# A change to a kernel

A Trainium2 kernel in raw Bass. Each change is traced through the code before it is run; then its result is given, and at the end why.

## The inputs

From the reference program:

~~~python
D_MODEL = 1024
BATCH = 1
SEQ = 512
DEPTH = 2
N_MEM = 256
NORM_EPS = 1e-6
NEG_INF = -1e30
ATTN_BLOCK = 128
LRU_WIDTH = 1024
LRU_BLOCKS = 16
LRU_BLOCK_DIM = LRU_WIDTH // LRU_BLOCKS
CONV_WIDTH = 4
LRU_C = 8.0
LRU_A_MIN = 0.9
LRU_A_MAX = 0.999
DIL_GROUPS = ((128, 1), (512, 4), (2048, 16))
DIL_HEADS = 4
DIL_HEAD_DIM = 128
DIL_WIDTH = DIL_HEADS * DIL_HEAD_DIM
DIL_QKV = len(DIL_GROUPS) * DIL_WIDTH
MEM_HEADS = 4
MEM_HEAD_DIM = 64
MEM_WIDTH = MEM_HEADS * MEM_HEAD_DIM
NSA_HEADS = 16
NSA_KV_GROUPS = 2
NSA_HEADS_PER_GROUP = NSA_HEADS // NSA_KV_GROUPS
NSA_HEAD_DIM = 64
NSA_WIDTH = NSA_HEADS * NSA_HEAD_DIM
NSA_KV = NSA_KV_GROUPS * NSA_HEAD_DIM
CMP_BLOCK = 32
CMP_STRIDE = 16
SLC_BLOCK = 64
SLC_TOP_N = 8
WIN_SIZE = 512
PHI_HIDDEN = 256
SEL_FORCE = 1e6
N_EVEN = (DEPTH + 1) // 2
N_ODD = DEPTH // 2
HAWK_IN_SPLITS = (LRU_WIDTH, LRU_WIDTH, DIL_QKV, DIL_QKV, DIL_QKV, DIL_WIDTH, MEM_WIDTH, MEM_WIDTH)
HAWK_IN = sum(HAWK_IN_SPLITS)
MEM_LEN = 256
def setup_inputs(seed=0):
    out = dict(first_inputs(seed))
    for name, value in second_inputs(seed + 1).items():
        if name != "x":
            out[name + "_2"] = value
    return out
def setup_inputs(seed=0):
    import zlib
    import numpy as np
    out = dict(_drawn_inputs(seed))
    spreads = {}
    factors = {'hawk_norm': 5.693,
     'hawk_gate_a_b': 8.0,
     'hawk_gate_x_b': 8.0,
     'hawk_mem_norm': 8.0,
     'nsa_norm': 7.273,
     'nsa_pe_k': 8.0,
     'nsa_pe_v': 2.949,
     'nsa_mem_norm': 8.0,
     'mem_2': 3.609,
     'lambda_q1_2': 4.649,
     'lambda_k1_2': 4.924,
     'lambda_q2_2': 8.0,
     'lambda_k2_2': 6.804,
     'diff_subln_g_2': 38.924,
     'w_mem_kv_2': 3.529,
     'w_br_mem_2': 3.528,
     'router_bias_2': 6.895}
    for name, (base, spread) in spreads.items():
        noise = np.random.default_rng([zlib.crc32(name.encode()), seed]).standard_normal(out[name].shape)
        drawn = base * np.exp(spread * noise) if base else spread * noise
        out[name] = __import__('jax').numpy.asarray(drawn.astype(out[name].dtype))
    for name, factor in factors.items():
        out[name] = (out[name] * factor).astype(out[name].dtype)
    return out
~~~

## The kernel

This version passes the check below. Parts that the changes do not touch are left out, as marked.

~~~python
import itertools
from collections import namedtuple
from contextlib import ExitStack, contextmanager
import concourse.bass as bass
import numpy as np
from concourse import mybir
F32 = mybir.dt.float32
F32R = mybir.dt.float32r
I32 = mybir.dt.int32
ALU = mybir.AluOpType
ACT = mybir.ActivationFunctionType
AX_X = mybir.AxisListType.X
P = 128
BANK = 512
SEQ = 512
TT = SEQ // P
D = 1024
DK = D // P
N_MEM = 256
MT = N_MEM // P
BIG = 1e30
LRU = 1024
CONV_W = 4
HAWK_COLS = dict(xa=0, za=1024, q=2048, k=3584, v=5120, zb=6656, qm=7168, zm=7424)
DIL_GROUPS, DIL_HEADS, DIL_HD = 3, 4, 128
# ... lines 26 to 29 left out
NSA_HEADS, NSA_GROUPS, NSA_HD = 16, 2, 64
# ... lines 31 to 33 left out
NSA_OUT = 1280
# ... lines 35 to 38 left out
N_EXPERTS, N_EGROUPS, PER_GROUP, D_FF = 16, 4, 4, 512
# ... lines 40 to 52 left out
    ps = ident = columns = w_slots = col = fetched = n_fetched = expert_fetched = router_loaded = None
@contextmanager
def stage(nc, *names):
    sems, every, number = {}, [], next(stages)
    for name in names:
        base, _, n = name.partition("*")
# ... lines 59 to 67 left out
def Tensors(nc):
    with ExitStack() as stack:
        def make(name, shape, dtype=F32):
            t = stack.enter_context(nc.sbuf_tensor(f"{name}_{next(tensors_made)}", shape, dtype))
            places[t.name] = (nc, nc.sbuf_base - 4 * int(np.prod(shape[1:])))
            return t
        yield make
# ... lines 75 to 88 left out
def as_r(ap):
    t = ap.tensor
    if t.name not in rounded_views:
        nc, offset = places[t.name]
        rounded_views[t.name] = nc.alloc_sbuf_tensor_at(f"{t.name}_r", list(t.shape), F32R, offset=offset)
    return bass.AP(rounded_views[t.name], ap.offset, ap.ap)
# ... lines 95 to 97 left out
    return bag(hi=sb(f"{name}_hi", [P, k, n]), lo=sb(f"{name}_lo", [P, k, n]))
def three_passes(pe, out, left, right, start, stop):
    pe.matmul(out, as_r(left[1]), as_r(right[0]), start=start, stop=False)
    pe.matmul(out, as_r(left[0]), as_r(right[1]), start=False, stop=False)
    return pe.matmul(out, as_r(left[0]), as_r(right[0]), start=False, stop=stop)
def split(dve, hi, lo, rounded, at, done):
    dve.tensor_copy(as_r(hi), lo).then_inc(rounded, 1)
    dve.wait_ge(rounded, at)
    dve.tensor_tensor(as_r(lo), lo, as_r(hi).bitcast(F32), ALU.subtract).then_inc(done, 1)
def weight_part(m, slot):
    w = m.w_slots[slot]
    return w[:, 0:4, :], w[:, 4:8, :]
def rows_of(w, k0, ks, col, n):
    return w[k0 * P:(k0 + ks) * P, col:col + n].rearrange("(k p) n -> p k n", p=P)
def fetch_ahead(nc, m, pieces):
    with stage(nc) as (block, s):
        @block.sync
        def _(sp):
            for slot, src in enumerate(pieces):
                sp.dma_start(weight_part(m, slot)[1][:, 0:src.shape[1], 0:src.shape[2]], src).then_inc(m.fetched, 16)
    m.n_fetched += len(pieces)
def take_fetched(sp, m, loaded):
    sp.wait_ge(m.fetched, 16 * m.n_fetched)
    sp.sem_inc(loaded, 16)
def job_pieces(job):
    return [rows_of(job["w"], 4 * slot, 4, job["col"], job["width"]) for slot in range(2)]
def projection(nc, m, xT, jobs, ahead=False, beside=None, angles=None, rider=None):
    ps = m.ps
    Chunk = namedtuple("Chunk", "job c per tile low turn wn read")
    plan, tiles, lows, turns, weighted, read = [], 0, 0, 0, 0, 0
    rider = rider or bag(names=(), dve={}, act={}, act_first=None, pool=None, sync=None)
    def tiles_of(job):
        if job["kind"] in "MG":
            return len(job["parts"])
        return job["width"] // P if job["kind"] == "T" else job.get("ntok", SEQ) // P
# ... lines 133 to 135 left out
    for job in jobs:
        for c in range(job["chunks"]):
            per = tiles_of(job)
            plan.append(Chunk(job, c, per, tiles, lows, turns, weighted, read))
            tiles += per
            if job["kind"] != "G":
                weighted, read = weighted + 1, tiles
            turns += per if job.get("turn") else 0
            lows += sum(has_low(job, j) for j in range(per))
    def bank_of(n, j):
        job = plan[n].job
# ... lines 147 to 153 stand in the diff
        kind, col, w, first_col, toks_of = job["kind"], j * P, job["width"], 0, [j]
        if kind == "M":
# ... lines 156 to 162 stand in the diff
                    cols = slice(col, col + P)
                    mm = three_passes(pe, ps[:, bank:bank + ntok], (hi[:, k, cols], lo[:, k, cols]),
                                      (x.hi[:, row, 0:ntok], x.lo[:, row, 0:ntok]), row == 0, row == DK - 1)
                else:
                    toks, cols = slice(t * P, (t + 1) * P), slice(first_col, first_col + w)
                    mm = three_passes(pe, ps[:, bank + at * w:bank + (at + 1) * w], (x.hi[:, row, toks], x.lo[:, row, toks]),
# ... lines 169 to 175 stand in the diff
            for n, (job, c, per, tile, low, turn, wn, read) in enumerate(plan):
                if job["kind"] == "G":
                    continue
                w = job["width"]
                for slot in range(2):
                    if ahead and n == 0:
                        take_fetched(sp, m, s.weights_loaded[slot])
                        continue
                    if wn and slot == 0:
                        sp.wait_ge(s.slot_read, wn)
                    elif wn:
                        sp.wait_ge(s.tile_ready, read)
                    sp.dma_start(weight_part(m, slot)[1][:, :, 0:w], rows_of(job["w"], 4 * slot, 4, job["col"] + c * w, w)).then_inc(
                        s.weights_loaded[slot], 16)
                if n == 0 and rider.sync:
                    rider.sync(sp, s)
        @block.vector
        def _(dve):
            def take_low(n):
                job, c, per, tile, low, turn, wn, read = plan[n]
                for j in range(per):
                    if has_low(job, j):
                        dve.wait_ge(s.tile_taken, tile + j + 1)
                        low_of = job["low"][j] if job["kind"] == "M" else job["low"]
                        low_of(dve, bank_of(n, j), c, j).then_inc(s.tile_split, 1)
            def take_turned(n):
                job, c, per, tile, low, turn, wn, read = plan[n]
# ... lines 203 to 205 left out
                for j in range(per):
# ... lines 207 to 214 left out
                    if j:
                        low_of_turned(raw, hi, scale, c, j - 1, turn)
                low_of_turned(raw, hi, scale, c, per - 1, turn)
            def low_of_turned(raw, hi, scale, c, j, turn):
# ... lines 219 to 224 stand in the diff
                if beside and n >= beside[0]:
                    dve.wait_ge(s.tile_taken, plan[n - 1].tile)
# ... lines 227 to 238 stand in the diff
                        next(work, None)
                        next(work, None)
                if n:
                    take_turned(n - 1)
            take_low(len(plan) - 1)
            for _ in work:
                pass
            if "last" in rider.dve:
                rider.dve["last"](dve, s)
        @block.tensor
        def _(pe):
            for n, (job, c, per, tile, low, turn, wn, read) in enumerate(plan):
                if n >= 2:
                    pe.wait_ge(s.tile_taken, plan[n - 1].tile)
                    if plan[n - 1].low:
                        pe.wait_ge(s.tile_split, plan[n - 1].low)
                    if plan[n - 1].turn:
                        pe.wait_ge(s.crossed, plan[n - 1].turn)
                if job["kind"] == "G":
                    job["ready"](pe, s)
# ... lines 259 to 266 stand in the diff
                        for i in range(before.per):
                            pe.wait_ge(s.tile_taken, before.tile + i + 1)
                            pe.matmul(bank_of(n - 1, i), m.late.rotate[:, :], before.job["turn"].raw[:, 4 * before.c + i, :],
                                      start=True, stop=True).then_inc(s.rotated, 1)
                mm.then_inc(s.slot_read, 1)
                pe.wait_ge(s.weights_split[1], 2 * wn + 2)
                for j in range(per):
                    products(pe, n, j, 1).then_inc(s.tile_ready, 1)
        @block.scalar
        def _(act):
            def take_turned(n):
                job, c, per, tile, low, turn, wn, read = plan[n]
                if job.get("turn"):
                    for j in range(per):
# ... lines 281 to 286 stand in the diff
                if n:
                    take_turned(n - 1)
                if job["kind"] == "G":
                    job["before"](act, s)
                for j in range(per):
                    act.wait_ge(s.tile_ready, tile + j + 1)
                    job["take"](act, bank_of(n, j), c, j).then_inc(s.tile_taken, 1)
                if n in rider.act:
                    rider.act[n](act, s)
        @block.gpsimd
        def _(pool):
            for n, (job, c, per, tile, low, turn, wn, read) in enumerate(plan):
                if job.get("turn"):
                    for j in range(per):
                        raw = job["turn"].raw[:, 4 * c + j, :]
                        pool.wait_ge(s.rotated, turn + j + 1)
                        pool.tensor_tensor(raw, raw, angles.cos, ALU.mult).then_inc(s.straight, 1)
            if rider.pool:
                rider.pool(pool, s)
def take_T(dst, func=ACT.Copy, first=0, per=4, scale=1.0):
    return lambda act, bank, c, j: act.activation(dst[:, per * c + (first + j), :], bank, func, scale=scale)
def take_N(dst, func=ACT.Copy, width=512):
    return lambda act, bank, c, j: act.activation(
        dst[:, j, c * width:(c + 1) * width], bank, func)
# ... lines 311 to 315 left out
def to_columns(nc, m, src, tiles, dst, gain=None, pair=None):
    n = src.shape[2] // P
    width = tiles * P
    with stage(nc, "turned", "taken", "split") as (block, s):
        @block.tensor
        def _(pe):
            for k in range(n):
                if k >= 8:
                    pe.wait_ge(s.split if pair else s.taken, k - 7)
                for t in range(tiles):
                    mm = pe.transpose(m.ps[:, (k % 8) * BANK + t * P:(k % 8) * BANK + (t + 1) * P],
                                      src[:, t, k * P:(k + 1) * P], m.ident[:, :])
                mm.then_inc(s.turned, 1)
        @block.scalar
        def _(act):
            for k in range(n):
                act.wait_ge(s.turned, k + 1)
                bank = m.ps[:, (k % 8) * BANK:(k % 8) * BANK + width]
                to = as_r(pair.hi[:, k, 0:width]) if pair else dst[k][:, 0:width]
                scale = 1.0 if gain is None else gain[:, k:k + 1]
                act.activation(to, bank, ACT.Copy, scale=scale).then_inc(s.taken, 1)
        if pair:
            @block.vector
            def _(dve):
                for k in range(n):
                    dve.wait_ge(s.taken, k + 1)
                    bank = m.ps[:, (k % 8) * BANK:(k % 8) * BANK + width]
                    dve.scalar_tensor_tensor(out=as_r(pair.lo[:, k, 0:width]), in0=bank,
                                             scalar=1.0 if gain is None else gain[:, k:k + 1],
                                             in1=as_r(pair.hi[:, k, 0:width]).bitcast(F32), op0=ALU.mult, op1=ALU.subtract).then_inc(s.split, 1)
# ... lines 346 to 352 left out
def layer_norm_rows(nc, m, x, gain, shift, fetch=None):
    with Tensors(nc) as sb, stage(nc, "row_loaded", "totalled", "averaged", "centred", "squared", "shifted",
# ... lines 355 to 367 left out
        def _(sp):
            sp.dma_start(g[:, :], gain.partition_broadcast(P)).then_inc(s.row_loaded, 16)
            sp.dma_start(b[:, :], shift.partition_broadcast(P)).then_inc(s.row_loaded, 16)
            if fetch:
                fetch(sp)
        @block.scalar
        def _(act):
            for t in range(TT):
                act.activation(scratch[:, t, :], x[:, t, :], ACT.Copy, accum_out=sums[:, t:t + 1]).then_inc(s.totalled, 1)
            for t in range(TT):
                act.wait_ge(s.averaged, 2)
                act.activation(squared[:, t, :], x[:, t, :], ACT.Square, bias=minus_mean[:, t:t + 1],
                               accum_out=squares[:, t:t + 1]).then_inc(s.squared, 1)
            act.wait_ge(s.shifted, 1)
            act.activation(root[:, :], var[:, :], ACT.Sqrt).then_inc(s.rooted, 1)
        @block.vector
        def _(dve):
            dve.wait_ge(s.totalled, TT)
            dve.tensor_scalar(mean[:, :], sums[:, :], 1.0 / D, None, ALU.mult).then_inc(s.averaged, 1)
            dve.tensor_scalar(minus_mean[:, :], sums[:, :], -1.0 / D, None, ALU.mult).then_inc(s.averaged, 1)
            dve.wait_ge(s.averaged, 2)
            dve.wait_ge(s.row_loaded, 32)
            for t in range(TT):
                dve.scalar_tensor_tensor(out=scratch[:, t, :], in0=x[:, t, :], scalar=mean[:, t:t + 1], in1=g[:, :],
                                         op0=ALU.subtract, op1=ALU.mult).then_inc(s.centred, 1)
            dve.wait_ge(s.squared, TT)
            dve.tensor_scalar(var[:, :], squares[:, :], 1.0 / D, LN_EPS, ALU.mult, ALU.add).then_inc(s.shifted, 1)
# ... lines 395 to 406 left out
def output_pieces(w):
    return [rows_of(w, k0, ks, 0, 512) for k0, ks in pieces_of(w.shape[0] // P)[:2]]
def output_product(nc, m, yT, w, x, rescale=1.0, ahead=False, rider=None):
    K = len(yT)
# ... lines 411 to 417 stand in the diff
            if rider.sync:
# ... lines 419 to 425 stand in the diff
                src = rows_of(w, k0, ks, n * 512, 512)
                sp.dma_start(weight_part(m, q % 2)[1][:, 0:ks, :], src).then_inc(s.weights_loaded[q % 2], 16)
        @block.tensor
# ... lines 429 to 449 stand in the diff
            done = 0
            def add(n):
                for t in range(TT):
                    dve.wait_ge(s.read, TT * ((n + 1) * per_half - 1) + t + 1)
                    cols = x[:, t, n * 512:(n + 1) * 512]
                    bank = 4 * n + t
# ... lines 456 to 469 stand in the diff
                    rider.dve[q](dve, s)
            add(1)
def running(values):
    return [0] + list(itertools.accumulate(values))
def unit_counts(units):
    return bag(pieces=running(len(u["pieces"]) for u in units),
# ... lines 476 to 478 left out
               products=running(u.get("products") is not None for u in units),
# ... lines 480 to 482 left out
def piece(mms, at, n, col, stat=0, parts=1, ready=None):
    return bag(mms=mms, at=at, n=n, col=col, stat=stat, parts=parts, ready=ready)
def unit(kind, pieces, chunks, closes=True, scales=True, mixes=False, **more):
    return dict(more, kind=kind, pieces=pieces, chunks=chunks, closes=closes, scales=scales, mixes=mixes)
def column_attention(nc, m, units, n_sets, lag, n_buf, n_slots, mode, tables=None, finish_by="dve", minus_lam=None,
                     zero_rows=(), zeros=None):
    ps = m.ps
# ... lines 490 to 493 left out
    width = 1280
# ... lines 495 to 497 left out
    with Tensors(nc) as sb, stage(nc, "scores_ready", "scanned", "spread_found", "exp_done", "factors_done", "weighed", "scaled",
# ... lines 499 to 501 left out
        for _ in range(n_buf + 2 - 6):
# ... lines 503 to 534 left out
        def _(sp):
            for rows in zero_rows:
                sp.dma_start(rows.rearrange("(b p) d -> p b d", p=P),
                             zeros[:, :].unsqueeze(1).broadcast_to([P, MAX_BLOCKS, D])).then_inc(s.cleared, 16)
            if zero_rows:
                sp.wait_ge(s.cleared, 16 * len(zero_rows))
        @block.tensor
        def _(pe):
# ... lines 543 to 568 left out
            def product(k):
# ... lines 570 to 580 left out
                products = u["products"](by_key[k % 2], cmp_keys)
# ... lines 582 to 593 left out
        def _(dve):
            count = 0
            def link(ins):
                nonlocal count
                count += 1
                ins.then_inc(s.step, 1)
# ... lines 600 to 658 left out
                        dve.tensor_tensor(w_, w_, u["gate"], ALU.mult).then_inc(s.weighed, 1)
# ... lines 660 to 671 left out
                        dve.tensor_copy(key_place(k, c), ps[:, c["at"]:c["at"] + c["n"]]).then_inc(s.copied_dve, 1)
# ... lines 673 to 688 left out
        def _(act):
            def exponent(k):
                u = units[k]
                slot = k % n_slots
                if u["kind"] == "plain":
                    wait_room(act, k)
                for n, p in enumerate(u["pieces"]):
# ... lines 696 to 701 left out
                    else:
                        for i in range(p.parts):
                            at = p.stat + i
                            ins = act.activation(part(p, e(k, p), i), part(p, score_ap(p), i), ACT.Exp,
# ... lines 706 to 731 left out
        def _(pool):
# ... lines 733 to 740 left out
            def scale(k):
                u = units[k]
                w = wt[:, k % n_slots, :]
                for n, p in enumerate(u["pieces"]):
                    if u["kind"] == "cmp":
                        blocks = e(k, p).rearrange("p (a n) -> p a n", n=32)
                        ins = pool.tensor_tensor(blocks, blocks, w.unsqueeze(2).broadcast_to([P, 16, 32]), ALU.mult)
# ... lines 748 to 790 left out
    per = P // hd
# ... lines 792 to 804 left out
def gated_by(yT, first=0):
# ... lines 806 to 825 left out
    K = LRU // P
# ... lines 827 to 876 left out
        def product(pe, bank, j):
            c = 2 * p + j // 2
            return pe.matmul(bank, blocks[j % 2][:, c, :], xc[:, c, :], start=True, stop=True)
# ... lines 880 to 886 left out
        return dict(kind="G", chunks=1, width=BANK, parts=range(4), ready=ready, product=product, before=before, take=take)
# ... lines 888 to 935 left out
        xT = columns_pair(sb, "hawk_xT", DK, SEQ)
        lruT = sb("lru_T", [P, DK, SEQ])
        w = a["hawk_w_in"][0]
        def job(name, chunks, width, kind, take, skip=0):
# ... lines 940 to 973 left out
        yT = [lruT[:, k, :] for k in range(DK)] + [restT[:, k, :] for k in range(DIL_HEADS + 2)]
# ... lines 975 to 981 left out
    placed, at = [], 0
# ... lines 983 to 989 left out
def normed_columns(nc, m, x, gain, xT, mem, mem_gain, memT, rows, pieces, blank=(), start=None):
# ... lines 991 to 1088 left out
        def _(pool):
            for t in blank:
                pool.memset(t[:, :, :, :], 0.0)
# ... lines 1092 to 1108 left out
        at = (0, 256, 256 + SEQ, 256 + 2 * SEQ)
        with stage(nc, "loaded") as (block, s):
            @block.sync
            def _(sp):
                for g, name in enumerate(("dist_near", "dist_by4", "dist_by16")):
                    sp.dma_start(dist[:, at[g]:at[g + 1]], a[name]).then_inc(s.loaded, 16)
                sp.wait_ge(s.loaded, 48)
# ... lines 1116 to 1168 left out
        def _(sp):
            for i, name in enumerate("kv"):
                sp.dma_start(w1[i], a[f"nsa_phi_{name}_w1"][0].rearrange("(k p) n -> p k n", p=P)).then_inc(s.w1_loaded[i], 16)
            w2k = a["nsa_phi_k_w2"][0].rearrange("(k p) n -> p k n", p=P)
            for h in range(2):
                sp.dma_start(w2[0][:, :, 64 * h:64 * h + 64], w2k).then_inc(s.w2_loaded, 16)
            sp.dma_start(w2[1][:, :, :], a["nsa_phi_v_w2"][0].rearrange("(k p) n -> p k n", p=P)).then_inc(s.w2_loaded, 16)
# ... lines 1176 to 1221 left out
        def _(act):
            for n in range(4):
                act.wait_ge(s.offset, n + 1)
                blocks = m.ps[:, (4 + n) * BANK:(4 + n) * BANK + NSA_GROUPS * n_col].rearrange("p (g n) -> p g n", n=n_col)
                act.activation(hid[:, n, :].rearrange("p (g n) -> p g n", n=N_CMP), blocks[:, :, 0:N_CMP], ACT.Silu,
                               bias=off[:, n:n + 1]).then_inc(s.hidden, 1)
def stack_halves(dst, per, scale=1.0):
# ... lines 1229 to 1233 left out
    def low(dve, bank, c, j):
        for h in range(2):
            n = 2 * (per * c + j) + h
            ins = dve.scalar_tensor_tensor(out=as_r(dst[64:128, n, :]), in0=bank[64 * h:64 * h + 64, :], scalar=scale,
                                           in1=as_r(dst[0:64, n, :]).bitcast(F32), op0=ALU.mult, op1=ALU.subtract)
        return ins
    return bag(hi=hi, low=low)
def twice_halves(dst, per=1):
    def hi(act, bank, c, j):
        for h in range(2):
            n = 2 * (per * c + j) + h
            for to in range(2):
                ins = act.activation(as_r(dst[64 * to:64 * to + 64, n, 0, :]), bank[64 * h:64 * h + 64, :], ACT.Copy)
        return ins
    def low(dve, bank, c, j):
        for h in range(2):
            n = 2 * (per * c + j) + h
            for to in range(2):
                ins = dve.tensor_tensor(as_r(dst[64 * to:64 * to + 64, n, 1, :]), bank[64 * h:64 * h + 64, :],
                                        as_r(dst[64 * to:64 * to + 64, n, 0, :]).bitcast(F32), ALU.subtract)
        return ins
    return bag(hi=hi, low=low)
# ... lines 1256 to 1262 left out
def nsa_layer(nc, m, a, x, moe):
# ... lines 1264 to 1266 left out
    with Tensors(nc) as sb:
        yT = sb("nsa_yT", [P, NSA_OUT // P, SEQ])
        with Tensors(nc) as sb1:
            qs = sb1("q_stack", [P, NSA_HEADS, SEQ])
            kc, vc = (sb1(n, [P, NSA_GROUPS, SEQ + CMP_BLOCK]) for n in ("kc", "vc"))
            ks, kw = (sb1(n, [P, NSA_GROUPS, 2, SEQ]) for n in ("ks", "kw"))
# ... lines 1273 to 1275 left out
            with Tensors(nc) as sb2:
                xT = columns_pair(sb2, "nsa_xT", DK, SEQ)
# ... lines 1278 to 1298 left out
        with Tensors(nc) as sb1:
            output_product(nc, m, [yT[:, k, :] for k in range(NSA_OUT // P)], a["nsa_w_out"][0], x, ahead=True,
                           rider=tables_rider(sb1, m, a))
def alibi_slopes(n):
    return [float(v) for v in np.exp2(-8.0 * np.arange(1, n + 1) / n).astype(np.float32)]
def nsa_attention(nc, m, a, qs, ks, kw, k_cmp, vs, vw, v_cmp, gates, yT, moe):
    with Tensors(nc) as sb:
# ... lines 1306 to 1313 left out
            def _(sp):
                sp.dma_start(causal[:, :], a["dist_causal"]).then_inc(s.loaded, 16)
                sp.dma_start(cmp_tab[:, :, :], a["dist_cmp"]).then_inc(s.loaded, 16)
                sp.dma_start(sees_any[:, :], a["sees_any"]).then_inc(s.loaded, 16)
                sp.wait_ge(s.loaded, 48)
            @block.gpsimd
            def _(pool):
                pool.memset(zeros[:, :], 0.0)
            @block.vector
            def _(dve):
                dve.wait_ge(s.loaded, 48)
                g = gates[:, 0, 0:3 * NSA_HEADS:3]
                dve.tensor_scalar(g, g, sees_any[:, 0:1], None, ALU.mult)
        units, unit_of = [], {}
        for q in range(NSA_HEADS // 4):
# ... lines 1329 to 1336 left out
            for h in range(4 * q, 4 * q + 4):
                for b, (k_, v_) in enumerate(((ks, vs), (kw, vw))):
                    first, last = h % 2 == 0 and b == 0, h % 2 == 1 and b == 1
                    def products(keys, cmp_keys, h=h, v_=v_, g=g, q=q, first=first):
                        cmp = [(v_cmp[:, g, (h % 4) // 2, :], cmp_keys[:, q % 2, :], 0, SEQ)] if first else []
                        at = 64 if h % 2 == 0 else 0
                        return cmp + causal_products(keys, lambda j: v_[:, j, g, at:at + P])
# ... lines 1344 to 1354 left out
        def build_quad(pool, q):
            for n in range(4):
                ins = pool.tensor_scalar(quads[:, q % 2, :, n, :], cmp_tab[:, :, :], -slopes[4 * q + n], 1.0, ALU.mult, ALU.mult)
# ... lines 1358 to 1361 left out
def tables_rider(sb, m, a):
# ... lines 1363 to 1399 left out
    def mem_low(ks):
        def run(dve, s):
            for k in ks:
                dve.wait_ge(s.mem_taken, k + 1)
                dve.tensor_tensor(as_r(memT.lo[:, k, :]), m.ps[:, bank_of(k):bank_of(k) + N_MEM], as_r(memT.hi[:, k, :]).bitcast(F32),
                                  ALU.subtract).then_inc(s.mem_split, 1)
        return run
    def act(eng, s):
        for k in range(DK):
            eng.wait_ge(s.mem_turned, k + 1)
            eng.activation(as_r(memT.hi[:, k, :]), m.ps[:, bank_of(k):bank_of(k) + N_MEM], ACT.Copy).then_inc(s.mem_taken, 1)
# ... lines 1411 to 1417 left out
    def link(dve, s, ins):
        counts["step"] += 1
        ins.then_inc(s.table_step, 1)
# ... lines 1421 to 1459 left out
def diff_attention(nc, m, a, q, k, v, minus_lam):
    with Tensors(nc) as sb:
# ... lines 1462 to 1464 left out
            def _(sp):
                sp.dma_start(mask[:, :], a["mask_causal"]).then_inc(s.loaded, 16)
                sp.wait_ge(s.loaded, 16)
        def score_mms(h, c):
            rows = slice(64 * c, 64 * c + 64)
            def mms(out, t):
                toks, keys = slice(t * P, (t + 1) * P), slice(0, (t + 1) * P)
# ... lines 1472 to 1485 left out
def gated_conv(dve, step, cb, cc, cu, z, weights, yT):
    K = CONV2 // P
# ... lines 1488 to 1491 left out
    for j in range(3):
        if j:
            dve.wait_ge(step, 2 + K * j)
        for k in range(K):
            col = weights[:, j * K + k:j * K + k + 1]
            if j == 0:
                ins = dve.tensor_scalar(yT[:, k, :], z[:, k, 0:SEQ], col, None, ALU.mult)
            else:
                ins = dve.scalar_tensor_tensor(out=yT[:, k, :], in0=z[:, k, j:j + SEQ], scalar=col, in1=yT[:, k, :],
                                               op0=ALU.mult, op1=ALU.add)
            ins.then_inc(step, 1)
        yield
    dve.wait_ge(step, 2 + 3 * K)
    dve.tensor_tensor(yT[:, :, :], yT[:, :, :], cb[:, :, :], ALU.mult)
    yield
def merge_branches(nc, m, xT, w_gates, branches, norm, mergedT):
    steps = [(n, b) for n in range(2) for b in range(3)]
    pieces = []
    for q, (n, b) in enumerate(steps):
        pieces += [(q, True, 0, False), (q, True, 4, True)]
# ... lines 1512 to 1518 stand in the diff
        prod = sb("prod", [P, 2, SEQ])
        y_hi = [sb("branch_hi", [P, b.tiles, SEQ]) for b in branches]
        sq = y_hi[2]
        picker = sb("head_picker", [P, DA_HEADS, DA_HEADS])
# ... lines 1523 to 1525 left out
        for b in branches:
            y_base.append(y_base[-1] + b.tiles)
        @block.sync
        def _(sp):
            for r, (q, gate, k0, last) in enumerate(pieces):
# ... lines 1531 to 1536 stand in the diff
                    src = rows_of(branches[b].w, k0, 4, n * 512, 512)
                sp.dma_start(weight_part(m, r % 2)[1], src).then_inc(
                    s.weights_loaded[r % 2], 16)
        @block.tensor
        def _(pe):
            def norm_sums():
                pe.wait_ge(s.picker_ready, 2)
                for h in range(DA_HEADS):
                    pe.wait_ge(s.squared, h + 1)
                    mm = pe.matmul(m.ps[0:DA_HEADS, 4 * BANK:5 * BANK], picker[:, h, :], sq[:, h, :], start=h == 0, stop=h == DA_HEADS - 1)
                mm.then_inc(s.summed, 1)
            def norm_spread():
                pe.wait_ge(s.norm_step, 6)
                for h in range(DA_HEADS):
                    bank = (4 + h % 4) * BANK
                    if h >= 4:
# ... lines 1553 to 1566 stand in the diff
                    right_hi, right_lo = y_hi[b], branches[b].y
                    pe.wait_ge(s.y_split, y_base[b] + k0 + 4)
                for j in range(4):
                    if k0 == 0 and q:
                        pe.wait_ge(s.gated if gate else s.multiplied, 4 * (q - 1) + j + 1)
                    bank = (j if gate else 4 + j) * BANK
                    for k in range(4):
                        mm = three_passes(pe, m.ps[:, bank:bank + BANK], (hi[:, k, j * P:(j + 1) * P], lo[:, k, j * P:(j + 1) * P]),
                                          (right_hi[:, k0 + k, :], right_lo[:, k0 + k, :]), k0 + k == 0, last and k == 3)
                    mm.then_inc(s.read, 1)
        @block.gpsimd
        def _(pool):
            pool.memset(picker[:, :, :], 0.0).then_inc(s.picker_ready, 1)
            pool.wait_ge(s.picker_ready, 1)
# ... lines 1581 to 1588 stand in the diff
                for j in range(4):
                    act.wait_ge(s.read, 4 * last_of[q, True] + j + 1)
                    if q:
                        act.wait_ge(s.multiplied, 4 * (q - 1) + j + 1)
                    act.activation(sig[:, j, :], m.ps[:, j * BANK:(j + 1) * BANK], ACT.Sigmoid).then_inc(s.gated, 1)
        @block.vector
        def _(dve):
# ... lines 1596 to 1603 left out
                dve.tensor_scalar(inv[:, :], inv[:, :], norm.factor, None, ALU.mult).then_inc(s.norm_step, 1)
            def scale_heads():
                for h in range(DA_HEADS):
                    bank = (4 + h % 4) * BANK
                    dve.wait_ge(s.spread, h + 1)
# ... lines 1609 to 1616 stand in the diff
                for k in range(branches[b].tiles):
                    counts[0] += 1
                    split(dve, y_hi[b][:, k, :], branches[b].y[:, k, :], s.rounded, counts[0], s.y_split)
            def merge(q):
                n, b = steps[q]
                for j in range(4):
                    dve.wait_ge(s.gated, 4 * q + j + 1)
                    dve.wait_ge(s.read, 4 * last_of[q, False] + j + 1)
# ... lines 1625 to 1627 left out
                    if b:
                        dve.wait_ge(s.multiplied, 4 * q + j + 1)
                        if b == 2:
                            dve.wait_ge(s.added, counts[1] - 3)
                        dve.tensor_tensor(dst, dst, prod[:, j % 2, :], ALU.add).then_inc(s.added, 1)
# ... lines 1633 to 1642 stand in the diff
                    split_branch(q)
                if r in merge_after:
                    merge(merge_after[r])
            merge(len(steps) - 1)
ROUTE_SIGNALS = ("col_turned", "col_taken", "logits_made", "logits_out", "logits_back", "step", "centred", "exped", "chosen", "ranked",
                 "placed", "tabled", "copied")
def route(block, s, sb, m, c, xT, x, moe):
    G, E = N_EGROUPS, PER_GROUP
# ... lines 1651 to 1660 left out
    slot = sb("slot", [P, 2, TT])
# ... lines 1662 to 1694 left out
    def _(act):
        for k in range(DK):
            act.wait_ge(s.col_turned, k + 1)
            act.activation(xT[:, k, :], m.ps[:, (k % 6) * BANK:(k % 6 + 1) * BANK], ACT.Copy).then_inc(s.col_taken, 1)
        act.wait_ge(s.logits_made, 1)
        act.activation(lgT[:, :], logit_bank, ACT.Copy).then_inc(s.logits_out, 1)
        act.wait_ge(s.centred, 1)
        act.activation(flat(sc[:, :, :]), flat(lg[:, :, :]), ACT.Exp).then_inc(s.exped, 1)
    @block.gpsimd
    def _(pool):
        pool.wait_ge(s.placed, 1)
        for t in range(TT):
            for i in range(2):
                pool.indirect_dma_start(out=moe.x_rows, out_offset=bass.IndirectOffsetOnAxis(ap=moe.slot[:, i * TT + t:i * TT + t + 1], axis=0),
                                        in_=x[:, t, :], in_offset=None).then_inc(s.copied, 16)
    @block.vector
    def _(dve):
        count = 0
        def link(ins):
            nonlocal count
            count += 1
            ins.then_inc(s.step, 1)
# ... lines 1717 to 1734 left out
        dve.tensor_tensor(lg[:, :, :], lg[:, :, :], spread(best[:, :], N_EXPERTS), ALU.subtract).then_inc(s.centred, 1)
# ... lines 1736 to 1787 left out
def expert_piece(a, layer, expert, p):
    name = ("w_exp_gate_2", "w_exp_up_2", "w_exp_down_2")[p // 2]
    ks = 4 if p < 4 else 2
# ... lines 1791 to 1807 left out
    after = {}
    for job in order:
        if job not in room:
# ... lines 1811 to 1814 left out
    for n, job in enumerate(order):
# ... lines 1816 to 1831 left out
def route_and_run_experts(nc, m, a, layer, x, columns, router, moe, raw, hi):
    F = D_FF // P
    order, room, after, uses = ring_plan()
    at = {job: n for n, job in enumerate(order)}
# ... lines 1836 to 1839 left out
    with Tensors(nc) as sb, stage(nc, *names, f"loaded*{RAW_ROOMS}", *(f"first_{n}" for n in names), "first_loaded*6", "first_y_left", *ROUTE_SIGNALS) as (block, s):
        route(block, s, sb, m, router, columns, x, moe)
        xe = sb("block_x", [P, D])
        xT = [columns_pair(sb, "block_xT", DK, P) for _ in range(2)]
# ... lines 1844 to 2135 left out
        def _(pool):
            for n in range(2 * TT):
                pool.indirect_dma_start(out=rows[:, n, :], out_offset=None, in_=moe.y_rows,
                                        in_offset=bass.IndirectOffsetOnAxis(ap=moe.slot[:, n:n + 1], axis=0)).then_inc(s.fetched[n], 16)
# ... lines 2140 to 2158 left out
        xT = columns_pair(sb, "x_cols", DK, SEQ)
# ... lines 2160 to 2217 left out
        def _(sp):
            sp.dma_start(g[:, :], a["final_norm"].rearrange("(a n) -> a n", a=1).partition_broadcast(P)).then_inc(s.gain_loaded, 16)
        @block.scalar
        def _(act):
            for t in range(TT):
                act.activation(squares[:, t, :], x[:, t, :], ACT.Square, accum_out=sums[:, t:t + 1]).then_inc(s.summed, 1)
            act.wait_ge(s.shifted, 1)
            act.activation(root[:, :], var[:, :], ACT.Sqrt).then_inc(s.rooted, 1)
        @block.vector
        def _(dve):
            dve.wait_ge(s.summed, TT)
            dve.tensor_scalar(var[:, :], sums[:, :], 1.0 / D, NORM_EPS, ALU.mult, ALU.add).then_inc(s.shifted, 1)
            dve.wait_ge(s.rooted, 1)
            dve.reciprocal(inv[:, :], root[:, :]).then_inc(s.inverted, 1)
            dve.wait_ge(s.inverted, 1)
            refine_rsqrt(dve, s.inverted, 1, var[:, :], inv[:, :], root[:, :])
            dve.wait_ge(s.gain_loaded, 16)
            for t in range(TT):
                dve.scalar_tensor_tensor(out=x[:, t, :], in0=x[:, t, :], scalar=inv[:, t:t + 1], in1=g[:, :], op0=ALU.mult, op1=ALU.mult)
# ... lines 2237 to 2268 left out
def program(nc, a, out):
    with Tensors(nc) as sb, nc.psum_tensor("ps", [P, 8 * BANK], F32) as ps:
        m = Chip()
        m.ps, m.col = ps, {}
# ... lines 2273 to 2293 left out
            def _(sp):
                sp.dma_start(out[0].rearrange("(t p) d -> p t d", p=P), x[:, :, :]).then_inc(s.stored, 16)
                sp.wait_ge(s.stored, 16)
# ... lines 2297 to 2309 left out
~~~

## The check

Each version is built for the chip and then run in the instruction-level simulator with its race detector on. The run must end, and the outputs must be finite and agree with the reference within bounds. A version can fail by a data race, a semaphore race, a deadlock, NaN or inf, wrong values, a read of memory that it has not written, or a refusal by the build. The simulator fills memory that was never written with NaN and refuses most reads of bytes that still belong to an earlier tile.

## Change 1, to the kernel above

~~~diff
--- before.py
+++ after.py
@@ -147,7 +147,7 @@
         cols = BANK if job["kind"] in "MG" else job.get("ntok", SEQ) if job["kind"] == "T" else job["width"]
         at = (4 * (n % 2) + j) * BANK
         return ps[:, at:at + cols]
-    def products(pe, n, j, slot):
+    def products(pe, n, j, slot, ks=range(4)):
         job = plan[n].job
         x, (hi, lo) = job.get("x", xT), weight_part(m, slot)
         bank = (4 * (n % 2) + j) * BANK
@@ -156,7 +156,7 @@
             kind, col, w = job["parts"][j]
             first_col, toks_of = col, range(TT)
         for at, t in enumerate(toks_of if kind == "N" else [0]):
-            for k in range(4):
+            for k in ks:
                 row = 4 * slot + k
                 if kind == "T":
                     ntok = job.get("ntok", SEQ)
@@ -169,7 +169,7 @@
                                       (hi[:, k, cols], lo[:, k, cols]), row == 0 and at == 0,
                                       row == DK - 1 and at == len(toks_of) - 1)
         return mm
-    with stage(nc, "weights_loaded*2", "rounded", "weights_split*2", "slot_read", "tile_ready", "tile_taken",
+    with stage(nc, "weights_loaded*2", "rounded", "weights_split*2", "first_rounded", "first_split", "slot_read", "tile_ready", "tile_taken",
                "tile_split", "rotated", "straight", "crossed", "summed", "hi_taken", "lo_taken", "beside", *rider.names) as (block, s):
         @block.sync
         def _(sp):
@@ -219,6 +219,14 @@
                 dve.wait_ge(s.hi_taken, turn + j + 1)
                 dve.scalar_tensor_tensor(out=as_r(raw[:, 4 * c + j, :]), in0=angles.turned[:, (turn + j) % 2, :], scalar=scale,
                                          in1=as_r(hi[:, 4 * c + j, :]).bitcast(F32), op0=ALU.mult, op1=ALU.subtract).then_inc(s.lo_taken, 1)
+            def low_of_first():
+                hi, lo = weight_part(m, 0)
+                w = plan[0].job["width"]
+                for k in range(4):
+                    dve.wait_ge(s.first_rounded, k + 1)
+                    dve.tensor_tensor(as_r(lo[:, k, 0:w]), lo[:, k, 0:w], as_r(hi[:, k, 0:w]).bitcast(F32),
+                                      ALU.subtract).then_inc(s.first_split, 1)
+            low_of_first()
             work = beside[1](dve, s.beside) if beside else iter(())
             for n, (job, c, per, tile, low, turn, wn, read) in enumerate(plan):
                 w = job["width"]
@@ -227,12 +235,12 @@
                 for slot in range(2):
                     if slot and n:
                         take_low(n - 1)
-                    if job["kind"] != "G":
+                    if job["kind"] != "G" and (n or slot):
                         dve.wait_ge(s.weights_loaded[slot], 16 * wn + 16)
                         hi, lo = weight_part(m, slot)
                         for k in (0, 2):
                             split(dve, hi[:, k:k + 2, 0:w], lo[:, k:k + 2, 0:w], s.rounded,
-                                  4 * wn + (2 * slot + k // 2 + 1), s.weights_split[slot])
+                                  4 * wn + (2 * slot + k // 2 - 1), s.weights_split[slot])
                     if (n, slot) in rider.dve:
                         rider.dve[n, slot](dve, s)
                     if beside and n >= beside[0]:
@@ -259,8 +267,14 @@
                     for j in range(per):
                         job["product"](pe, bank_of(n, j), j).then_inc(s.tile_ready, 1)
                     continue
-                pe.wait_ge(s.weights_split[0], 2 * wn + 2)
-                for j in range(per):
+                if n:
+                    pe.wait_ge(s.weights_split[0], 2 * wn)
+                else:
+                    for k in range(4):
+                        pe.wait_ge(s.first_split, k + 1)
+                        for j in range(per):
+                            mm = products(pe, 0, j, 0, [k])
+                for j in range(per if n else 0):
                     mm = products(pe, n, j, 0)
                     if j == 0 and n and plan[n - 1].job.get("turn"):
                         before = plan[n - 1]
@@ -281,6 +295,11 @@
                         act.wait_ge(s.summed, turn + j + 1)
                         act.activation(as_r(job["turn"].hi[:, 4 * c + j, :]), angles.turned[:, (turn + j) % 2, :], ACT.Copy,
                                        scale=job["turn"].scale).then_inc(s.hi_taken, 1)
+            act.wait_ge(s.weights_loaded[0], 16)
+            for k in range(4):
+                hi, lo = weight_part(m, 0)
+                w = plan[0].job["width"]
+                act.activation(as_r(hi[:, k, 0:w]), lo[:, k, 0:w], ACT.Copy).then_inc(s.first_rounded, 1)
             if rider.act_first:
                 rider.act_first(act, s)
             for n, (job, c, per, tile, low, turn, wn, read) in enumerate(plan):
@@ -411,7 +430,8 @@
     steps = [(n, k0, ks) for n in range(2) for k0, ks in pieces_of(K)]
     per_half = len(steps) // 2
     rider = rider or bag(names=(), sync=None, pe={}, dve={}, act=None)
-    with Tensors(nc) as sb, stage(nc, "weights_loaded*2", "rounded", "y_split", "weights_split", "read", *rider.names) as (block, s):
+    with Tensors(nc) as sb, stage(nc, "weights_loaded*2", "first_loaded", "rounded", "y_rounded", "y_split", "first_rounded", "first_split",
+                                  "weights_split", "read", *rider.names) as (block, s):
         hi = sb("y_hi", [P, K, SEQ])
         @block.sync
         def _(sp):
@@ -419,7 +439,13 @@
                 rider.sync(sp, s)
             for q, (n, k0, ks) in enumerate(steps):
                 if ahead and q < 2:
-                    take_fetched(sp, m, s.weights_loaded[q])
+                    take_fetched(sp, m, s.weights_loaded[1] if q else s.first_loaded)
+                    if not q:
+                        sp.sem_inc(s.first_loaded, 16)
+                    continue
+                if q == 0:
+                    for k in (0, 2):
+                        sp.dma_start(weight_part(m, 0)[1][:, k:min(k + 2, ks), :], rows_of(w, k, min(2, ks - k), 0, 512)).then_inc(s.first_loaded, 16)
                     continue
                 if q >= 2:
                     sp.wait_ge(s.read, TT * (q - 1))
@@ -429,21 +455,38 @@
         def _(pe):
             for q, (n, k0, ks) in enumerate(steps):
                 w_hi, w_lo = weight_part(m, q % 2)
-                pe.wait_ge(s.y_split, k0 + ks)
-                pe.wait_ge(s.weights_split, q + 1)
-                for t in range(TT):
+                def product(t, k):
                     toks = slice(t * P, (t + 1) * P)
                     bank = 4 * n + t
+                    return three_passes(pe, m.ps[:, bank * BANK:(bank + 1) * BANK],
+                                        (hi[:, k0 + k, toks], yT[k0 + k][:, toks]), (w_hi[:, k, :], w_lo[:, k, :]),
+                                        k0 + k == 0, k0 + k == K - 1)
+                if q == 0:
                     for k in range(ks):
-                        mm = three_passes(pe, m.ps[:, bank * BANK:(bank + 1) * BANK],
-                                          (hi[:, k0 + k, toks], yT[k0 + k][:, toks]), (w_hi[:, k, :], w_lo[:, k, :]),
-                                          k0 + k == 0, k0 + k == K - 1)
-                    mm.then_inc(s.read, 1)
+                        pe.wait_ge(s.y_split, k + 1)
+                        pe.wait_ge(s.first_split, k + 1)
+                        for t in range(TT):
+                            mm = product(t, k)
+                            if k == ks - 1:
+                                mm.then_inc(s.read, 1)
+                else:
+                    pe.wait_ge(s.y_split, k0 + ks)
+                    pe.wait_ge(s.weights_split, q)
+                    for t in range(TT):
+                        for k in range(ks):
+                            mm = product(t, k)
+                        mm.then_inc(s.read, 1)
                 if q in rider.pe:
                     rider.pe[q](pe, s)
-        if rider.act:
-            @block.scalar
-            def _(act):
+        @block.scalar
+        def _(act):
+            w_hi, w_lo = weight_part(m, 0)
+            for k in range(K):
+                if k < steps[0][2]:
+                    act.wait_ge(s.first_loaded, 16 * (k // 2) + 16)
+                    act.activation(as_r(w_hi[:, k, :]), w_lo[:, k, :], ACT.Copy).then_inc(s.first_rounded, 1)
+                act.activation(as_r(hi[:, k, :]), yT[k], ACT.Copy).then_inc(s.y_rounded, 1)
+            if rider.act:
                 rider.act(act, s)
         @block.vector
         def _(dve):
@@ -456,14 +499,17 @@
                     dve.scalar_tensor_tensor(out=cols, in0=cols, scalar=rescale,
                                              in1=m.ps[:, bank * BANK:(bank + 1) * BANK], op0=ALU.mult, op1=ALU.add)
             for q, (n, k0, ks) in enumerate(steps):
-                if n == 0:
-                    for k in range(k0, k0 + ks):
-                        done += 1
-                        split(dve, hi[:, k, :], yT[k], s.rounded, done, s.y_split)
                 w_hi, w_lo = weight_part(m, q % 2)
-                dve.wait_ge(s.weights_loaded[q % 2], 16 * (q // 2) + 16)
-                done += 1
-                split(dve, w_hi[:, 0:ks, :], w_lo[:, 0:ks, :], s.rounded, done, s.weights_split)
+                for k in range(k0, k0 + ks) if n == 0 else ():
+                    if q == 0:
+                        dve.wait_ge(s.first_rounded, k + 1)
+                        dve.tensor_tensor(as_r(w_lo[:, k, :]), w_lo[:, k, :], as_r(w_hi[:, k, :]).bitcast(F32), ALU.subtract).then_inc(s.first_split, 1)
+                    dve.wait_ge(s.y_rounded, k + 1)
+                    dve.tensor_tensor(as_r(yT[k]), yT[k], as_r(hi[:, k, :]).bitcast(F32), ALU.subtract).then_inc(s.y_split, 1)
+                if q:
+                    dve.wait_ge(s.weights_loaded[q % 2], 16 * ((q + 1) // 2))
+                    done += 1
+                    split(dve, w_hi[:, 0:ks, :], w_lo[:, 0:ks, :], s.rounded, done, s.weights_split)
                 if q == per_half:
                     add(0)
                 if q in rider.dve:
@@ -1512,7 +1558,8 @@
         K = branches[b].tiles
         pieces += [(q, False, k, k + 4 == K) for k in range(0, K, 4)]
     last_of = {(q, gate): r for r, (q, gate, k0, last) in enumerate(pieces) if last}
-    with Tensors(nc) as sb, stage(nc, "weights_loaded*2", "rounded", "y_split", "weights_split", "read", "gated",
+    with Tensors(nc) as sb, stage(nc, "weights_loaded*2", "first_loaded", "early_rounded", "first_split", "rounded", "y_split",
+                                  "weights_split", "read", "gated",
                                   "multiplied", "added", "picker_ready", "squared", "summed", "norm_step", "rooted", "spread",
                                   "normed") as (block, s):
         sig = sb("sig", [P, 4, SEQ])
@@ -1531,6 +1578,10 @@
                 n, b = steps[q]
                 if r >= 2:
                     sp.wait_ge(s.read, 4 * (r - 1))
+                if r == 0:
+                    for k in (0, 2):
+                        sp.dma_start(weight_part(m, 0)[1][:, k:k + 2, :], rows_of(w_gates, k, 2, branches[b].gate * D, 512)).then_inc(s.first_loaded, 16)
+                    continue
                 if gate:
                     src = rows_of(w_gates, k0, 4, branches[b].gate * D + n * 512, 512)
                 else:
@@ -1553,14 +1604,23 @@
                         pe.wait_ge(s.normed, h - 3)
                     pe.matmul(m.ps[:, bank:bank + BANK], m.ident[0:DA_HEADS, h:h + 1].broadcast_to([DA_HEADS, P]), inv[:, :],
                               start=True, stop=True).then_inc(s.spread, 1)
-            norm_sums()
             for r, (q, gate, k0, last) in enumerate(pieces):
                 n, b = steps[q]
                 hi, lo = weight_part(m, r % 2)
+                if r == 0:
+                    for k in range(4):
+                        pe.wait_ge(s.first_split, k + 1)
+                        for j in range(4):
+                            mm = three_passes(pe, m.ps[:, j * BANK:(j + 1) * BANK], (hi[:, k, j * P:(j + 1) * P], lo[:, k, j * P:(j + 1) * P]),
+                                              (xT.hi[:, k, :], xT.lo[:, k, :]), k == 0, False)
+                            if k == 3:
+                                mm.then_inc(s.read, 1)
+                    norm_sums()
+                    continue
                 if r == 2:
                     norm_spread()
                     pe.wait_ge(s.normed, DA_HEADS)
-                pe.wait_ge(s.weights_split, r + 1)
+                pe.wait_ge(s.weights_split, r)
                 if gate:
                     right_hi, right_lo = xT.hi, xT.lo
                 else:
@@ -1581,8 +1641,19 @@
             pool.memset(flat(picker[:, :, :])[:, 0:DA_HEADS * DA_HEADS:DA_HEADS + 1], 1.0).then_inc(s.picker_ready, 1)
         @block.scalar
         def _(act):
+            def round_early(hi, lo):
+                for k in range(4):
+                    act.activation(as_r(hi[:, k, :]), lo[:, k, :], ACT.Copy).then_inc(s.early_rounded, 1)
+            hi, lo = weight_part(m, 0)
+            for k in (0, 2):
+                act.wait_ge(s.first_loaded, 8 * k + 16)
+                for i in (k, k + 1):
+                    act.activation(as_r(hi[:, i, :]), lo[:, i, :], ACT.Copy).then_inc(s.early_rounded, 1)
             for h in range(DA_HEADS):
                 act.activation(sq[:, h, :], norm.y[:, h, :], ACT.Square).then_inc(s.squared, 1)
+            act.wait_ge(s.weights_loaded[1], 16)
+            round_early(*weight_part(m, 1))
+            round_early(y_hi[0], branches[0].y)
             act.wait_ge(s.norm_step, 1)
             act.activation(root, var, ACT.Sqrt).then_inc(s.rooted, 1)
             for q in range(len(steps)):
@@ -1609,8 +1680,14 @@
                     dve.scalar_tensor_tensor(out=norm.y[:, h, :], in0=norm.y[:, h, :], scalar=norm.gain, in1=m.ps[:, bank:bank + BANK],
                                              op0=ALU.mult, op1=ALU.mult).then_inc(s.normed, 1)
                 dve.wait_ge(s.normed, DA_HEADS)
+            def low_early(at, hi, lo, done):
+                for k in range(4):
+                    dve.wait_ge(s.early_rounded, at + k + 1)
+                    ins = dve.tensor_tensor(as_r(lo[:, k, :]), lo[:, k, :], as_r(hi[:, k, :]).bitcast(F32), ALU.subtract)
+                    if done or k == 3:
+                        ins.then_inc(done or s.weights_split, 1)
             def split_weights(r):
-                dve.wait_ge(s.weights_loaded[r % 2], 16 * (r // 2) + 16)
+                dve.wait_ge(s.weights_loaded[r % 2], 16 * ((r + 1) // 2))
                 counts[0] += 1
                 split(dve, *weight_part(m, r % 2), s.rounded, counts[0], s.weights_split)
             def split_branch(b):
@@ -1633,10 +1710,14 @@
                         counts[1] += 1
             merge_after = {min(last_of[q, False] + 1, len(pieces) - 1): q for q in range(len(steps) - 1)}
             for r, (q, gate, k0, last) in enumerate(pieces):
-                split_weights(r)
                 if r == 0:
+                    low_early(0, *weight_part(m, 0), s.first_split)
+                elif r == 1:
+                    low_early(4, *weight_part(m, 1), None)
+                    low_early(8, y_hi[0], branches[0].y, s.y_split)
                     invert()
-                    split_branch(0)
+                else:
+                    split_weights(r)
                 if r == 2:
                     scale_heads()
                 if q in (1, 2) and gate and k0 == 4:
~~~

### Trace

1. The diff, in order.
 - `products` gains `ks`, so one k row of a slot can be issued. It touches PSUM banks `4*(n%2)+j`.
 - `projection` adds semaphores `first_rounded` and `first_split`. Chunk 0, slot 0 is rounded by ACT and subtracted by DVE, one k at a time. The `rounded` and `weights_split[0]` counts shift by 2.
 - `output_product` adds `first_loaded`, `y_rounded`, `first_rounded` and `first_split`. Piece 0 arrives in two DMAs, ACT rounds y and the first weights, and the `weights_loaded` and `weights_split` counts shift.
 - `merge_branches` adds `first_loaded`, `early_rounded` and `first_split`. Piece 0 arrives in two DMAs, pieces 0 and 1 and branch 0 are rounded on ACT, and `norm_sums` moves after piece 0.

2. `products` with `[k]`: does a partial k order break the accumulation? For kind T, n=0, the order is k=0 on banks 0..per-1, then k=1, and so on. `row == 0` starts each bank once. For kind M with token parts, k=0 at=0 carries the start, and at=1.. overwrite their own columns because the bits are clear. At k=1 those columns have their bits set, so the matmuls add. The Trainium skill's PSUM page gives exactly this rule for disjoint columns sharing one `first_mm`. Slot 1 then runs with start False. Closed.

3. `projection` counts. Slot 0 of n=0 no longer splits. At wn=0, slot 1 the `rounded` targets are 4*0+2+0-1=1 and 2. At wn=1, slot 0 they are 3 and 4, and slot 1 gives 5 and 6. That is one increment per split, in order. `weights_split[0]` reaches 2 after wn=1, and PE waits `2 * wn` = 2. At wn=5 it waits 10, and ten have been made. `weights_split[1]` still makes two for wn=0 and PE waits 2. Consistent.

4. Ordering in `projection`. ACT waits `weights_loaded[0]` at 16, writes `hi` and increments `first_rounded`. DVE waits k+1, rewrites `lo` in place and increments `first_split`. PE waits k+1 before reading row k. Could the reload of slot 0 meet ACT's wait? SP waits `s.slot_read` at 1, which the last slot-0 matmul raises, after `first_split` reached 4, which follows ACT's wait. Only one DMA on `weights_loaded[0]` is in flight at that wait. DVE's next wait on it is 32. Closed. For `ahead`, `take_fetched` adds 16 through `sem_inc`, which is also one increment.

5. Does ACT or DVE block in a cycle at the start of `projection`? ACT needs only the SP load, DVE needs ACT, and PE needs DVE. SP's first two loads wait on neither. `act_first` comes later on ACT, after work with no wait on PE. No cycle in the printed lines. ACT writing an `as_r` view with `Copy` is legal; `to_columns` has the same operand form.

6. `output_product` counts. Step q=0 no longer uses `weights_loaded[0]`. q=1 waits slot 1 at 16*(2//2)=16, q=2 slot 0 at 16, q=3 slot 1 at 32, q=4 slot 0 at 32. SP's loads match these. `weights_split` has q increments after step q, and PE waits `q`. `done` counts only the remaining `split` calls, so its target runs 1, 2, 3. Closed.

7. y in `output_product`. ACT reads `yT[k]`, writes `hi[:, k, :]` and raises `y_rounded`. DVE waits k+1 before overwriting `yT[k]` and raises `y_split`; PE waits `k + 1` at q=0 and `k0 + ks` later. ACT runs through all K without waiting on PE or DVE, so `rider.act` is only delayed. Whether `rider.sync` waits on anything is in left-out lines. Nothing printed forms a cycle.

8. `first_loaded` in `output_product`. With `ahead`, `take_fetched` adds 16 and `sp.sem_inc(s.first_loaded, 16)` adds 16 more, both after `m.fetched`, so any order is harmless. Without `ahead`, `for k in (0, 2): sp.dma_start(...).then_inc(s.first_loaded, 16)` issues two DMAs with no wait between them, and ACT waits `16 * (k // 2) + 16`, which is 16 for k=0 and 1, then 32. Can the 16 be reached by a mixture of the two DMAs' increments? Yes. Each DMA posts up to 16 separate +1 writes. The skill's DMA page says completion is not FIFO per issuing engine, and that with two DMAs in flight on one semaphore the lower wait can pass before the first has fully landed. ACT could then read rows 0 and 1 of `lo` early.

9. Is that place reached? The visible call with `ahead=True` avoids it, and the other calls are left out. `merge_branches` has no such condition: at r=0, `for k in (0, 2)` always issues both DMAs into `first_loaded`, then `continue`. ACT executes `act.wait_ge(s.first_loaded, 8 * k + 16)`, which is 16 at k=0 and 32 at k=2. Does something between the two issues hold the second back? The SP lines between them contain only the loop; `if r >= 2` does not apply. Both are in flight together, so the wait at 16 can be met by, say, 10 increments of the first and 6 of the second. Does any later wait shield the first read? No: ACT's next instruction reads `lo[:, 0, :]`.

10. Contrast with other shared semaphores, to see whether the count is waited whole. `row_loaded` gets two DMAs and is waited at 32; `loaded` gets three and is waited at 48; `weights_loaded` has one in flight per slot. Those waits need every increment. The new 16 does not.

11. Remaining counts in `merge_branches`. `early_rounded` gives 4, 8, 12 in ACT's program order, matching `low_early(0)`, `(4)`, `(8)`. r=1: `weights_split` becomes 1 at k==3 and PE waits 1. r=2: `split_weights` waits slot 0 at 16*(3//2)=16, which is the first `weights_loaded[0]` DMA, and PE waits 2. r=3 waits slot 1 at 32. SP at r=2 waits `read` at 4, which piece 0 supplies at k==3.

12. `low_early(8, ...)` makes four `y_split`, right if branch 0 has four tiles; its tile count is in a left-out line. `norm_sums` writes bank 4 while piece 0 used banks 0 to 3, and piece 2 writes bank 4 only after `norm_spread`. ACT's squares, then `round_early`, wait only on SP, so `invert` gets `summed`: no deadlock.

13. Weighing. The counts, accumulations and cycles close. The partial wait at 16 on `first_loaded` with two DMAs outstanding, certain to be executed in `merge_branches`, does not. Its order is unguarded on every schedule, even where the values come out right. The forecast is that the race detector reports a wait that different increments can meet, before any wrong value matters. The remaining chance of a pass lies in the detector treating the two same-queue DMAs as ordered.

Verdict before the run: it fails with a semaphore race (chance of passing: 12 in 100).

### Result

The version failed with a semaphore race.

~~~text
SemaphoreRace: Activation (I-13431) waits for semaphore $105 first_loaded_26_0 >= 16, which can be met by SP (I-12315) (incremented it to 16) and also by SP (I-12316) (incremented it to 32): on hardware the wait may pass after either.
~~~

## Trying a fix

Steps 8 and 9 found this: Activation I-13431 is the wait at 16 on `first_loaded_26_0`; SP I-12315 and I-12316 are the paired DMAs, raising it to 16 and 32. Each half needs its own semaphore, in both functions; this keeps ACT's early start.

~~~diff
--- before.py
+++ after.py
@@ -431,5 +431,5 @@
     per_half = len(steps) // 2
     rider = rider or bag(names=(), sync=None, pe={}, dve={}, act=None)
-    with Tensors(nc) as sb, stage(nc, "weights_loaded*2", "first_loaded", "rounded", "y_rounded", "y_split", "first_rounded", "first_split",
+    with Tensors(nc) as sb, stage(nc, "weights_loaded*2", "first_loaded*2", "rounded", "y_rounded", "y_split", "first_rounded", "first_split",
                                   "weights_split", "read", *rider.names) as (block, s):
         hi = sb("y_hi", [P, K, SEQ])
@@ -440,11 +440,11 @@
             for q, (n, k0, ks) in enumerate(steps):
                 if ahead and q < 2:
-                    take_fetched(sp, m, s.weights_loaded[1] if q else s.first_loaded)
+                    take_fetched(sp, m, s.weights_loaded[1] if q else s.first_loaded[0])
                     if not q:
-                        sp.sem_inc(s.first_loaded, 16)
+                        sp.sem_inc(s.first_loaded[1], 16)
                     continue
                 if q == 0:
                     for k in (0, 2):
-                        sp.dma_start(weight_part(m, 0)[1][:, k:min(k + 2, ks), :], rows_of(w, k, min(2, ks - k), 0, 512)).then_inc(s.first_loaded, 16)
+                        sp.dma_start(weight_part(m, 0)[1][:, k:min(k + 2, ks), :], rows_of(w, k, min(2, ks - k), 0, 512)).then_inc(s.first_loaded[k // 2], 16)
                     continue
                 if q >= 2:
@@ -484,5 +484,5 @@
             for k in range(K):
                 if k < steps[0][2]:
-                    act.wait_ge(s.first_loaded, 16 * (k // 2) + 16)
+                    act.wait_ge(s.first_loaded[k // 2], 16)
                     act.activation(as_r(w_hi[:, k, :]), w_lo[:, k, :], ACT.Copy).then_inc(s.first_rounded, 1)
                 act.activation(as_r(hi[:, k, :]), yT[k], ACT.Copy).then_inc(s.y_rounded, 1)
@@ -1559,5 +1559,5 @@
         pieces += [(q, False, k, k + 4 == K) for k in range(0, K, 4)]
     last_of = {(q, gate): r for r, (q, gate, k0, last) in enumerate(pieces) if last}
-    with Tensors(nc) as sb, stage(nc, "weights_loaded*2", "first_loaded", "early_rounded", "first_split", "rounded", "y_split",
+    with Tensors(nc) as sb, stage(nc, "weights_loaded*2", "first_loaded*2", "early_rounded", "first_split", "rounded", "y_split",
                                   "weights_split", "read", "gated",
                                   "multiplied", "added", "picker_ready", "squared", "summed", "norm_step", "rooted", "spread",
@@ -1581,5 +1581,5 @@
                 if r == 0:
                     for k in (0, 2):
-                        sp.dma_start(weight_part(m, 0)[1][:, k:k + 2, :], rows_of(w_gates, k, 2, branches[b].gate * D, 512)).then_inc(s.first_loaded, 16)
+                        sp.dma_start(weight_part(m, 0)[1][:, k:k + 2, :], rows_of(w_gates, k, 2, branches[b].gate * D, 512)).then_inc(s.first_loaded[k // 2], 16)
                     continue
                 if gate:
@@ -1647,5 +1647,5 @@
             hi, lo = weight_part(m, 0)
             for k in (0, 2):
-                act.wait_ge(s.first_loaded, 8 * k + 16)
+                act.wait_ge(s.first_loaded[k // 2], 16)
                 for i in (k, k + 1):
                     act.activation(as_r(hi[:, i, :]), lo[:, i, :], ACT.Copy).then_inc(s.early_rounded, 1)
~~~

Each semaphore now receives one DMA's 16, or one `sem_inc` of 16 with `ahead`, so a wait at 16 counts all its increments. The `*2` form is that of `weights_loaded*2`. One more semaphore per stage could matter only if the total is nearly used up. The larger risk is a second fault behind the first, most likely in a rider or in the tile count of branch 0, on left-out lines; the printed counts close. Chance of passing: 84 in 100.

The patched version passed the check.

The pass confirms that the semaphore race is gone; the patched version was not run on a chip. It cures the fault: each `first_loaded` wait at 16 now needs every increment of its own DMA, and ACT still starts on the first half. It gives up no overlap, only one semaphore more per stage. The message names no function and one run covered both, so neither hunk is proven alone. No further place shows in the printed lines.

## Why change 1 failed

A wait for the count of a DMA in flight is safe from an increment that it did not count only if that increment is ordered after the wait or after the counted ones. Two DMAs issued back to back give neither order, as the Trainium skill's DMA page bears out.

Before the change, piece 0 was one DMA on `weights_loaded[0]`, waited at its full 16.

A chip could be harmed on the DMA paths: that page reports stale data read on trn2 with two DMAs in flight on one semaphore, so ACT could round stale bytes of rows 0 and 1 into `hi` (not run). The `ahead` pair is harmless, since its two `sem_inc` follow the wait on `m.fetched` in SP's order.

The trace in hindsight. The forecast was right. Step 9 decided it, with the rule from step 8.

Steps 3, 6 and 11 hold on a recount: the `rounded` targets in `projection` are 1, 2, then 3, 4, 5, 6; `weights_split[0]` reaches 2 against a wait of 2; `early_rounded` goes to 4, 8, 12.

The result settles the doubt in step 13: the checker does not treat the completion increments of these two transfers, both issued by SP, as ordered. The pass of the patched version supports the closed counts in the simulator only. Step 5 on `rider.act_first`, step 7 on `rider.sync`, step 9 on the other calls and step 12 on branch 0's tile count touch left-out lines; no second fault showed there.

To carry over. When a load is split into several DMAs so that a consumer can start on the first part, check that each part has its own semaphore, or that the wait is for the full sum of all DMAs in flight on the shared one, or that each later DMA on it is issued only after that wait or after the counted DMAs have completed.
